# A change to a kernel

A Trainium2 kernel in Tile. Each change is traced through the code before it is run; then its result is given, and at the end why.

## The inputs

From the reference program:

~~~python
D_MODEL = 1024
BATCH = 1
SEQ = 512
DEPTH = 1
HEAD_DIM = 64
N_DIFF_HEADS = (D_MODEL // 2) // (2 * HEAD_DIM)
N_DIL_HEADS = (D_MODEL // 2) // HEAD_DIM
DIFF_WIDTH = N_DIFF_HEADS * 2 * HEAD_DIM
DIL_WIDTH = N_DIL_HEADS * HEAD_DIM
MIX_WIDTH = DIFF_WIDTH + DIL_WIDTH
D_FF = 256 * ((8 * D_MODEL // 3 + 255) // 256)
DILATED_CONFIGS = ((128, 1), (512, 4), (2048, 16))
NUM_BUCKETS = 32
MAX_DISTANCE = 2048
N_BIAS_COLS = 2 * N_DIFF_HEADS + N_DIL_HEADS
Q_BLOCK = 128
EPS = 1e-6
kernel_name = 'hybrid_diffattn_dilated_macaron'
_drawn_inputs = setup_inputs
def setup_inputs(seed: int = 0) -> dict:
    key = jax.random.key(seed)
    ks = jax.random.split(key, 20)
    f32 = jnp.float32
    nrm = lambda k, shape, scale: jax.random.normal(k, shape, f32) * scale
    gain = lambda k, shape: 1.0 + 0.05 * jax.random.normal(k, shape, f32)
    return {
        'x': jax.random.normal(ks[0], (BATCH, SEQ, D_MODEL), f32),
        'ffn1_norm': gain(ks[1], (DEPTH, D_MODEL)),
        'ffn1_w_gate': nrm(ks[2], (DEPTH, D_MODEL, D_FF), D_MODEL ** -0.5),
        'ffn1_w_up': nrm(ks[3], (DEPTH, D_MODEL, D_FF), D_MODEL ** -0.5),
        'ffn1_w_down': nrm(ks[4], (DEPTH, D_FF, D_MODEL), D_FF ** -0.5),
        'mix_norm': gain(ks[5], (DEPTH, D_MODEL)),
        'w_in': nrm(ks[6], (DEPTH, D_MODEL, 3 * MIX_WIDTH), D_MODEL ** -0.5),
        'lambda_q1': nrm(ks[7], (DEPTH, HEAD_DIM), 0.1),
        'lambda_k1': nrm(ks[8], (DEPTH, HEAD_DIM), 0.1),
        'lambda_q2': nrm(ks[9], (DEPTH, HEAD_DIM), 0.1),
        'lambda_k2': nrm(ks[10], (DEPTH, HEAD_DIM), 0.1),
        'subln_gain': gain(ks[11], (DEPTH, 2 * HEAD_DIM)),
        'w_out': nrm(ks[12], (DEPTH, MIX_WIDTH, D_MODEL), MIX_WIDTH ** -0.5),
        'ffn2_norm': gain(ks[13], (DEPTH, D_MODEL)),
        'ffn2_w_gate': nrm(ks[14], (DEPTH, D_MODEL, D_FF), D_MODEL ** -0.5),
        'ffn2_w_up': nrm(ks[15], (DEPTH, D_MODEL, D_FF), D_MODEL ** -0.5),
        'ffn2_w_down': nrm(ks[16], (DEPTH, D_FF, D_MODEL), D_FF ** -0.5),
        'rel_bias': nrm(ks[17], (NUM_BUCKETS, N_BIAS_COLS), 0.3),
        'final_norm': gain(ks[18], (D_MODEL,)),
    }
def setup_inputs(seed=0):
    import zlib
    import numpy as np
    out = dict(_drawn_inputs(seed))
    spreads = {}
    factors = {'lambda_k1': 25.056,
     'lambda_q2': 27.944,
     'lambda_k2': 42.028,
     'ffn2_norm': 3.125,
     'lambda_q1': 8.0,
     'mix_norm': 3.91}
    for name, (base, spread) in spreads.items():
        noise = np.random.default_rng([zlib.crc32(name.encode()), seed]).standard_normal(out[name].shape)
        drawn = base * np.exp(spread * noise) if base else spread * noise
        out[name] = __import__('jax').numpy.asarray(drawn.astype(out[name].dtype))
    for name, factor in factors.items():
        out[name] = (out[name] * factor).astype(out[name].dtype)
    return out
~~~

## The kernel

This version passes the check below. Parts that the changes do not touch are left out, as marked.

~~~python
import heapq
import math
from contextlib import ExitStack
import numpy as np
import concourse.bacc as _bacc
import concourse.bass as bass
import concourse.tile as _tile
from concourse import mybir
from concourse._compat import with_exitstack
from concourse.bass_utils import run_bass_kernel_spmd as _run
from concourse.masks import make_identity
F32 = mybir.dt.float32
# ... lines 13 to 17 left out
P = 128
S = 512
D = 1024
FF = 2816
KD = D // P
JF = FF // P
HD = 64
NQ = S // P
EPS = 1e-6
LAM0 = 0.8 - 0.6 * math.exp(-0.3 * 0)
NB = 32
MAXD = 2048
RL = 640
BIG = 1.0e30
LAM_MAX = 1.0e30
WARM = 7
DIRECT = (0, 7)
EARLY = (5, 3)
PAIRED = (6, 4)
PLAIN = 6
SEVEN = (("a11", "w", "b11"), ("s3", "z", "t3"), ("s2", "x", "t2"), ("a12", "w", "b21"),
         ("s1", "y", "t1"), ("a22", "x", "t4"), ("s4", "y", "b22"))
LAST_SEVEN = SEVEN[:4] + (SEVEN[5], SEVEN[4], SEVEN[6])
# ... lines 41 to 46 stand in the diff
PLACE = 1024 + 64
F32_MAX = 3.4028234e38
# ... lines 49 to 54 stand in the diff
    nc = tc.nc
    V, A, G, T = nc.vector, nc.scalar, nc.gpsimd, nc.tensor
    ctx.enter_context(tc.manual_schedule(engines={mybir.EngineType.PE}))
    cp = ctx.enter_context(tc.tile_pool(name="cp", bufs=1))
    sl = ctx.enter_context(tc.tile_pool(name="sl", bufs=1))
    tp = ctx.enter_context(tc.tile_pool(name="tp", bufs=2))
    wp = ctx.enter_context(tc.tile_pool(name="wp", bufs=3))
    sp = ctx.enter_context(tc.tile_pool(name="sp", bufs=4))
    pp = ctx.enter_context(tc.tile_pool(name="pp", bufs=4, space=PSUM))
    dp = ctx.enter_context(tc.tile_pool(name="dp", bufs=1, space=DRAM))
    def slot(i, nm, dt=F32):
        return sl.tile([P, S], dt, tag=f"slot{i}", name=nm)
    def mm_bank(nm):
        return pp.tile([P, S], F32, tag="mm", name=nm, bufs=4)
    cp.tile([P, 96], F32, tag="pad", name="pad")
    xh = [cp.tile([P, S], F32R, tag=f"xh{k}", name=f"xh{k}") for k in range(KD)]
    xl = [cp.tile([P, S], F32R, tag=f"xl{k}", name=f"xl{k}") for k in range(KD)]
# ... lines 72 to 74 left out
    x = [None] + [cp.tile([P, S], F32, tag=f"x{k}", name=f"x{k}")[:] for k in range(1, KD)]
    x0 = sp.tile([P, S + 4 * KD + 1], F32, tag="x0", name="x0", bufs=1)
    sm = x0[:, S:]
    x[0] = x0[:, :S]
    w_all = wp.tile([P, 6 * PLACE], F32R, tag="w", name="w", bufs=1)
# ... lines 80 to 84 left out
    def load_w(src, nm, n=1024, shift=0):
        raw = wp.tile([P, 1024], F32, tag="raw", name=f"raw_{nm}")
        nc.sync.dma_start(raw[:, :n], src)
        return (raw, *w_place(shift))
    def split_w(raw, h, l, a, b):
        A.copy(h[:, a:b], raw[:, a:b])
        V.tensor_tensor(l[:, a:b], raw[:, a:b], h[:, a:b].bitcast(F32), op=ALU.subtract)
    def get_w(src, nm, n=1024, shift=0):
        raw, h, l = load_w(src, nm, n, shift)
        split_w(raw, h, l, 0, n)
        return h, l
    def mm3(po, wh, wl, mh, ml, first, last, on=False):
        T.matmul(po, wh, mh, start=first, stop=False, skip_group_check=on)
        T.matmul(po, wh, ml, start=False, stop=False, skip_group_check=on)
        T.matmul(po, wl, mh, start=False, stop=last, skip_group_check=on)
    def gain(norm, k):
        return sm[:, norm * KD + k:norm * KD + k + 1]
    def split_x(k, norm, h, l, both=False):
# ... lines 103 to 108 left out
        V.scalar_tensor_tensor(l[:], x[k], g, h[:].bitcast(F32), op0=ALU.mult, op1=ALU.subtract)
    def early_x(nm):
        return ([slot(28 + k, f"eh{nm}{k}", F32R) for k in range(KD)],
                [slot(36 + k, f"el{nm}{k}", F32R) for k in range(KD)])
# ... lines 113 to 118 left out
            G.tensor_tensor(sq[:], sq[:], t[:], op=ALU.add)
    def rsqrt_steps(v, n, nm):
        yi = sp.tile([P, n], I32, tag=f"yi{n}", name=f"yi_{nm}", bufs=2)
        t = sp.tile([P, n], F32, tag=f"yt{n}", name=f"yt_{nm}", bufs=2)
        y = yi[:].bitcast(F32)
        def guess():
            V.tensor_single_scalar(yi[:], v.bitcast(I32), 1, op=ALU.logical_shift_right)
            V.tensor_scalar(yi[:], yi[:], -1.0, float(0x5F3759DF), op0=ALU.mult, op1=ALU.add)
        def newton():
            V.scalar_tensor_tensor(t[:], y, -0.5, y, op0=ALU.mult, op1=ALU.mult)
            V.tensor_tensor(t[:], t[:], v, op=ALU.mult)
            V.scalar_tensor_tensor(y, t[:], 1.5, y, op0=ALU.add, op1=ALU.mult)
        return y, [guess, newton, newton, newton]
    def rsqrt_small(v, n, nm):
        y, steps = rsqrt_steps(v, n, nm)
        for f in steps:
            f()
# ... lines 136 to 142 stand in the diff
            v = sp.tile([P, NQ], F32, tag="nv", name=f"nv_{nm}", bufs=1)
            V.tensor_scalar_add(v[:], ps[:, :NQ], EPS)
            y = rsqrt_small(v[:], NQ, nm)
            col = res["col"] = sp.tile([P, NQ], F32, tag="rcol", name=f"rcol_{nm}", bufs=1)
            V.tensor_copy(col[:], y)
            dg = res["dg"] = tp.tile([P, S], F32, tag="ptb", name=f"dg_{nm}")
            for i in range(NQ):
                V.tensor_scalar_mul(dg[:, i * P:(i + 1) * P], ident[:], col[:, i:i + 1])
        def spread():
            pb = pp.tile([P, S], F32, tag="s", name=f"bc_{nm}", bufs=2)
            T.matmul(pb[:], ones_m[:], res["dg"][:], start=True, stop=True)
            bc = res["bc"] = cp.tile([P, S], F32, tag="rbc", name=f"rbc_{nm}")
            V.tensor_copy(bc[:], pb[:])
        return means, spread
    def ffn(wgu, wst, wd, wdg, n0, n1, norm, early, res, nm, hooks, ended, first=None,
# ... lines 158 to 169 stand in the diff
                bc = res["bc"]
                V.tensor_tensor(t1[:], pg[:], bc[:], op=ALU.mult)
                A.activation(t1[:], t1[:], AF.Silu)
                t2 = tp.tile([P, S], F32, tag="ob", name=f"t2{nm}{j}")
                V.tensor_tensor(t2[:], pu[:], bc[:], op=ALU.mult)
                V.tensor_tensor(t1[:], t2[:], t1[:], op=ALU.mult)
            else:
                A.activation(t1[:], pg[:], AF.Silu)
                V.tensor_tensor(t1[:], pu[:], t1[:], op=ALU.mult)
            activated(j, t1)
        def normed_x(p):
            for k in (2 * p, 2 * p + 1):
                n = slot(8 + k, f"nx{nm}{k}")
                nx.append(n)
                V.scalar_tensor_tensor(n[:], x[k], gain(norm, k), res["bc"][:],
                                       op0=ALU.mult, op1=ALU.mult)
                A.copy(xh[k][:], n[:])
                V.tensor_tensor(xl[k][:], n[:], xh[k][:].bitcast(F32), op=ALU.subtract)
        def t_places():
            rows = [tp.tile([P, 5 * HS], F32R, tag=f"pr{p % 2}", name=f"tt{nm}{p}")
                    for p in range(4)]
            more = tp.tile([P, 12 * HS], F32R, tag="tx", name=f"tx{nm}", bufs=1)
# ... lines 192 to 232 stand in the diff
        for j in range(PLAIN + 8, JF, 2):
# ... lines 234 to 240 stand in the diff
                ops.append((u, o))
                starts.append(now)
                now += PLAIN_STEP if u[0] == "p" else STEP
        starts.append(now)
        def rows(u):
            if u[0] == "d":
                return wdg[u[1], u[2]], wdg[u[1], u[2] + 1]
            return [wst[u[1] + i - n1][int(u[0] == "u")] for i in range(2)]
# ... lines 249 to 256 stand in the diff
            return PAIR_SLOTS[(u[1] - PLAIN) // 2 % 4][o:o + 2]
        sums, raws, second, made, half, g, hs = {}, {}, {}, {}, [], {}, {}
        def weight_sums(u):
            r0, r1 = rows(u)
            a11, a21, a22 = r0[:, :512], r1[:, :512], r1[:, 512:]
            sums[u] = []
            for i, (a, b) in enumerate(((a21, a22), (a11, a21))):
                t = slot(sum_slots(u)[i], f"s{2 * i + 1}{nm}{'_'.join(map(str, u))}")
# ... lines 265 to 270 stand in the diff
            for a in whole:
                t = wp.tile([P, 1024], F32, tag="raw", name=f"raw{len(raws[u])}{nm}{u[0]}")
                nc.sync.dma_start(t[:, :a.shape[-1]], a)
                raws[u].append(t)
        def source(t):
            u, o = ops[t]
            r0 = raws[u][0]
            if o[0] == "p":
                return r0[:, :PLAIN * P]
            return {"a11": r0[:, :512], "a12": r0[:, 512:], "a22": raws[u][-1][:, :512],
                    "s1": sums[u][0][:], "s3": sums[u][1][:], "s2": second.get(u),
                    "s4": second.get(u)}[o[0]]
        def total(t):
            u, o = ops[t]
            r0 = raws[u][0]
            if o[0] == "s2":
                s2 = second[u] = tp.tile([P, S], F32, tag="ob", name=f"s2{nm}{t}")[:]
                V.tensor_tensor(s2, sums[u][0][:], r0[:, :512], op=ALU.add)
            else:
                V.tensor_tensor(second[u], r0[:, 512:], second[u], op=ALU.add)
        def high(t):
            u, o = ops[t]
# ... lines 293 to 296 left out
            else:
                if not half:
                    h, l = w_place(ODD)
                    half.extend([(h[:, :512], l[:, :512]), (h[:, 512:], l[:, 512:])])
                    if t and ops[t - 1][1][0] == "p":
                        half.pop(0)
                made[t] = half.pop(0)
            A.copy(made[t][0], source(t))
        def low(t):
            h, l = made[t]
            V.tensor_tensor(l, source(t), h.bitcast(F32), op=ALU.subtract)
        def moving(u, block):
            if u[0] == "d":
                return [hs[PLAIN + 8 * u[1] + 2 * p][block] for p in range(4)]
            if block[0] == "b":
                k, c = int(block[1]) - 1, (left, right)[int(block[2]) - 1]
                return [(xh[2 * p + k][:, c], xl[2 * p + k][:, c]) for p in range(4)]
            i = ("t1", "t3", "t4", "t2").index(block)
            c = slice(i * HS, (i + 1) * HS)
            return [(th[p][i] if p == 3 else th[p][:, c], tl[p][:, c]) for p in range(4)]
        events, count = [], [0]
        def at(time, rank, f, *a):
            count[0] += 1
            heapq.heappush(events, (time, rank, count[0], f, a))
        def put(time, f, *a):
            at(time, 0, f, *a)
        def run(until):
            while events and events[0][0] <= until:
                _, _, _, f, a = heapq.heappop(events)
                f(*a)
        def add(o, a, b):
            V.tensor_tensor(o, a, b, op=ALU.add)
        def mul(o, a, b):
            V.tensor_tensor(o, a, b, op=ALU.mult)
        def less(o, a, b):
            V.tensor_tensor(o, a, b, op=ALU.subtract)
        def stt(o, a, f, b, op1):
            V.scalar_tensor_tensor(o, a, f, b, op0=ALU.mult, op1=op1)
        def product(t):
            u, o = ops[t]
            h, l = made.pop(t)
            if o[0] == "p":
                m = u[1]
                po = mm_bank(f"pd{nm}{m}")
                for k in range(PLAIN):
                    c = slice(k * P, (k + 1) * P)
                    mm3(po[:], h[:, c], l[:, c], ah[k][:], al[k][:], k == 0, k == PLAIN - 1)
                put(starts[t + 1], stt, x[m], po[:], 0.5, x[m], ALU.add)
                return
            if t == begin[u]:
                made[u] = {}
                for b, tag in zip("wxyz", bank_tags(u)):
                    made[u][b] = pp.tile([P, S], F32, tag=tag, name=f"p{b}{u[0]}{nm}{t}",
                                         bufs=4 if tag == "mm" else 2)[:, :HS]
            banks = made[u]
            seeded = o[0] not in ("a11", "s3")
            if t == 0 or ops[t - 1][1][0] == "p":
                T.matmul(banks[o[1]][:, :P], h[:, :P], moving(u, o[2])[0][0][:, :P],
                         start=True, stop=False, skip_group_check=True)
            for p, mv in enumerate(moving(u, o[2])):
                c = slice(p * P, (p + 1) * P)
                mm3(banks[o[1]], h[:, c], l[:, c], *mv, not seeded and p == 0, p == 3, seeded)
            if o[0] == "a11":
                at(starts[t + 1], -1, A.copy, banks["x"], banks["w"])
            elif o[0] == "s2":
                at(starts[t + 1], -1, A.copy, banks["y"], banks["x"])
            elif u[0] == "d":
                down_step(starts[t + 1], u, o[0], banks)
            else:
                pair_step(starts[t + 1], u, o[0], banks)
# ... lines 367 to 373 stand in the diff
            p7 = (sq if u[0] == "u" else res["bc"])[:, left]
            def silu(r, c, p, scale=1.0):
# ... lines 376 to 390 stand in the diff
                    put(t, add, res["bc"][:, right], py, p7)
                elif o == "a22":
                    put(t, add, p7, px, p7)
# ... lines 394 to 403 stand in the diff
                    put(t, mul, g0[:, left], pw, g0[:, left])
                elif o == "s1":
                    put(t, add, sq[:, right], py, p7)
                elif o == "a22":
                    put(t, add, sq[:, left], px, p7)
                    put(t, stt, g1[:], sq[:], -1.0, g1[:], ALU.mult)
                elif o == "s4":
                    put(t, mul, g0[:, right], py, g0[:, right])
                    kept(j, t - STEP, t - 3 * STEP, t)
        def kept(j, t1, t0, t2):
            g0, g1 = g[j][0], g[j][1]
            def cast(o, a):
                A.copy(o, a)
            def rest(o, a, h):
                V.tensor_tensor(o, a, h.bitcast(F32), op=ALU.subtract)
            def parts(t, h, l, a):
                put(t, cast, h, a)
                put(t + STEP, rest, l, a, h)
            if j < PLAIN:
                for r, t in ((1, t1), (0, t2)):
                    h = ah[j + r] = slot(j + r, f"ah{nm}{j + r}", F32R)
                    l = al[j + r] = slot(JF + j + r, f"al{nm}{j + r}", F32R)
                    parts(t + STEP, h[:], l[:], g[j][r][:])
                return
            places = [lambda n=n, i=i: slot(i, f"h{n}{nm}{j}", F32R)
                      for n, i in enumerate(PAIR_SLOTS[(j - PLAIN) // 2 % 4])]
            t = {}
            def b11():
                t["b"] = places[0]()
                A.copy(t["b"][:, left], g0[:, left])
            def b2():
                t["h2"] = places[1]()
                A.copy(t["h2"][:], g1[:])
# ... lines 437 to 439 left out
            def t0_parts():
                t["h0"] = places[3]()
                A.copy(t["h0"][:], g0[:])
# ... lines 443 to 445 left out
            def t1_parts():
                t["h1"] = places[5]()
                A.copy(t["h1"][:], g1[:])
            def t1_rest():
                t["l1"] = places[6]()
                rest(t["l1"][:], g1[:], t["h1"][:])
                b = hs[j] = {"b11": (t["b"][:, left], t["b"][:, right])}
                for n, i, c in (("b21", 2, left), ("b22", 2, right), ("t1", 0, left),
                                ("t3", 0, right), ("t4", 1, left), ("t2", 1, right)):
                    b[n] = t[f"h{i}"][:, c], t[f"l{i}"][:, c]
            put(t0 + STEP, b11)
            put(t0 + 2 * STEP, lambda: rest(t["b"][:, right], g0[:, left], t["b"][:, left]))
            put(t1 + STEP, b2)
            n = max(t1, t2)
            put(n, less, g0[:, left], g0[:, left], g0[:, right])
            put(n + STEP, b2_rest)
            put(n + STEP, less, g0[:, right], g1[:, right], g0[:, right])
            at(n + 2 * STEP, 0.5, t0_parts)
# ... lines 464 to 470 stand in the diff
            _, group, m = u
            pw, px, py, pz = (banks[b] for b in "wxyz")
            p7 = res["bc"][:, left]
            x0_, x1_ = x[m], x[m + 1]
            if o == "s3":
                put(t, A.copy, p7, pz)
                for c in (left, right):
                    put(t + STEP, stt, x1_[:, c], p7, -0.5, x1_[:, c], ALU.add)
            elif o == "a12":
                put(t, stt, x0_[:, left], pw, 0.5, x0_[:, left], ALU.add)
            elif o == "s1":
                put(t, stt, x1_[:, right], py, -0.5, x1_[:, right], ALU.add)
            elif o == "a22":
                put(t, stt, x1_[:, left], px, -0.5, x1_[:, left], ALU.add)
            else:
                put(t, stt, x0_[:, right], py, 0.5, x0_[:, right], ALU.add)
            if last is not None and u == units[-1]:
# ... lines 488 to 494 stand in the diff
                    at(starts[t] - 2 * PLAIN_STEP, 1, load, u)
                    at(starts[t] - 3 * STEP, 3, high, t)
                    at(starts[t] - 2 * STEP, 2.5, low, t)
                else:
                    if t == begin[u]:
                        if u != units[0]:
                            time, s0 = starts[t] - 14 * STEP, sum_slots(u)
                            if s0 in seen:
                                time = max(time, starts[begin[seen[s0]] + 2])
# ... lines 504 to 513 stand in the diff
                    at(starts[t] - 4 * STEP, 3, high, t)
                    if o[0] == "a11" and t and ops[t - 1][1][0] != "p":
                        at(starts[t] - 2 * STEP, 0.5, low, t)
                    else:
                        at(starts[t] - 3 * STEP, 2.5, low, t)
                at(starts[t], 4, product, t)
# ... lines 520 to 547 stand in the diff
            else:
# ... lines 549 to 555 stand in the diff
                        o = kk * 256 + c * P
                        mm3(pt[:], wh[:, o:o + P], wl[:, o:o + P], mv[0][k][:], mv[1][k][:],
                            k == 0, k == KD - 1)
                    if (j, k) in hooks:
# ... lines 560 to 575 stand in the diff
    G.memset(ones_d[:], 1.0 / D)
    A.copy(one[:], ones_d[:])
    warm = pp.tile([P, S], F32, tag="s", name="warm", bufs=2)
    for i in range(WARM):
        T.matmul(warm[:, :P], ones_m[:], ones_m[:], start=True, stop=True)
    heads = [[mm_bank(f"p{c}a{j}") for c in "gu"] for j in range(2)]
    sqts = {}
    early = early_x("a")
    def add_square(k):
        V.tensor_tensor(sq[:], sq[:], sqts[k][:], op=ALU.add)
    with tc.manual_schedule(engines={mybir.EngineType.DVE, mybir.EngineType.Activation}):
        for t in range(4):
            raw = wp.tile([P, 1024], F32, tag="raw", name=f"raw_f{t}")
            h, l = w_place()
            for kk in range(2):
                k = 2 * t + kk
                if k == 0:
# ... lines 593 to 596 left out
                for c0, c1 in pieces:
                    nc.sync.dma_start(raw[:, c0:c1], wf[t, :, c0:c1])
                split_x(k, 0, early[0][k], early[1][k], k == 0)
                for c0, c1 in pieces:
                    split_w(raw, h, l, c0, c1)
                if k == 0:
                    square_x(0)
                else:
                    sqts[k] = slot(4 + k, f"sqt{k}")
# ... lines 606 to 608 left out
                for j in range(2):
                    for c in range(2):
                        o = kk * 512 + (2 * j + c) * P
                        mm3(heads[j][c][:], h[:, o:o + P], l[:, o:o + P],
                            early[0][k][:], early[1][k][:], k == 0, k == KD - 1)
        add_square(KD - 1)
# ... lines 615 to 626 left out
    def bias_rows():
        oh, rb, ac = bias_in
        bv = tp.tile([P, 1280], F32, tag="pr1", name="bv")[:16, :RL]
        for c0 in (0, 320):
            pb = pp.tile([P, S], F32, tag="s", name=f"pbias{c0}", bufs=2)
            T.matmul(pb[:16, :320], rb, oh[:, c0:c0 + 320], start=True, stop=True)
            V.tensor_tensor(bv[:, c0:c0 + 320], ac[:, c0:c0 + 320], pb[:16, :320],
                            op=ALU.subtract)
        nc.gpsimd.dma_start(dt_[:], bv)
    def strip(h, i):
        b = slot(8 + i, f"strip{h}")
# ... lines 638 to 641 left out
    n1 = {}
    means, spread = rstd("n1", n1)
    means()
    def squared(m, t, put):
        if m == 1:
            put(t + STEP, A.activation, sq[:], x[m], AF.Square)
# ... lines 648 to 650 left out
            sqt[0] = tp.tile([P, S], F32, tag="ptb", name=f"sqd{m}")
            A.activation(sqt[0][:], x[m], AF.Square)
        put(t + STEP, square)
        put(t + 2 * STEP, lambda: V.tensor_tensor(sq[:], sq[:], sqt[0][:], op=ALU.add))
    def to_mixer(m, t, put):
        g = gain(1, m)
        put(t + STEP, lambda: A.activation(xh[m][:], x[m], AF.Copy, scale=g))
        squared(m, t, put)
        put(t + 2 * STEP, lambda: V.scalar_tensor_tensor(xl[m][:], x[m], g, xh[m][:].bitcast(F32),
                                                  op0=ALU.mult, op1=ALU.subtract))
    ffn(wgu1, wst1, wd1, wdg1, EARLY[0], PAIRED[0], 0, early, n1, "a", {(2, 2): spread}, to_mixer,
# ... lines 662 to 665 left out
    V.tensor_tensor(lp, lt[:, 0:2, :], lt[:, 2:4, :], op=ALU.mult)
    ls = sp.tile([P, 2], F32, tag="lme", name="ls", bufs=1)
    V.reduce_sum(ls[:], lp, axis=AX.X)
    A.activation(ls[:], ls[:], AF.Exp)
    V.tensor_tensor(nlam[:], ls[:, 1:2], ls[:, 0:1], op=ALU.subtract)
    V.tensor_scalar_add(nlam[:], nlam[:], -LAM0)
    V.tensor_tensor(keep[:], nlam[:], nlam[:], op=ALU.subtract)
# ... lines 673 to 678 left out
    V.tensor_scalar(kap_eps[:], kap[:], EPS, kap[:], op0=ALU.mult, op1=ALU.mult)
    V.tensor_scalar(kap_top[:], kap[:], F32_MAX, kap[:], op0=ALU.mult, op1=ALU.mult)
    V.tensor_scalar_mul(sub8[:], sm[:, 4 * KD:4 * KD + 1], 1.0 - LAM0)
    plan = ["v0", "q0", "q1", "v1", "q2", "q3", "q4", "v2", "q5", "q6", "v3", "q7"]
    v_end = [8 * plan.index(f"v{u // 2}") + 8 for u in range(8)]
    at = {}
    def put(t, rank, f, *a):
        at.setdefault(t, []).append((rank, f, a))
    units, chunks = [], []
    held = {}
    def unit(src, nm, shift=0):
        units.append((src, nm, 1024, shift))
        return len(units) - 1
    loaded, ready, later = {}, {}, []
    def load(n):
        if n < len(units) and n not in loaded:
            loaded[n] = load_w(*units[n])
            ready[n] = loaded[n][1:]
    def high(n, c):
        raw, h, l = loaded[n]
        A.copy(h[:, c:c + 512], raw[:, c:c + 512])
    def low(n, c):
        raw, h, l = loaded[n]
        V.tensor_tensor(l[:, c:c + 512], raw[:, c:c + 512], h[:, c:c + 512].bitcast(F32),
                        op=ALU.subtract)
    def prep(n, now=False):
        if n >= len(units):
            return
        load(n)
        for c in (0, 512):
            if now:
                split_w(*loaded[n], c, c + 512)
            else:
                later.append((lambda c=c: high(n, c), lambda c=c: low(n, c)))
    def ahead(n):
        prep(n + 2)
        load(n + 3)
        return ready[n]
    vt = {}
    def v_chunks(qr):
        vi, hf = qr // 2, qr % 2
        us = [unit(wv[qr, c], f"v{qr}{c}", WIDE) for c in range(2)]
        st = {}
        def chunk(c):
# ... lines 723 to 728 left out
            wh, wl = ready[us[kh]]
            xs = slice(i * P, (i + 1) * P)
            if c == 0:
                T.matmul(po[:, :P], xh[0][:, xs], wh[:, :P], start=True, stop=True)
            for k in range(4 * kh, 4 * kh + 4):
                o = (k % 4) * 256
                T.matmul(po, xh[k][:, xs], wh[:, o:o + 256], start=k == 0, stop=False)
                T.matmul(po, xl[k][:, xs], wh[:, o:o + 256], start=False, stop=False)
                T.matmul(po, xh[k][:, xs], wl[:, o:o + 256], start=False, stop=k == KD - 1)
            if kh == 1:
                if hf == 0:
                    vt[vi, i] = slot(vi * 4 + i, f"v{vi}{i}")
                A.activation(vt[vi, i][:, hf * 256:hf * 256 + 256], po, AF.Copy,
# ... lines 742 to 746 left out
    lo, hi = slice(0, 64), slice(64, 128)
    def qk_chunks(u):
        us = [unit(wqk[u, hf], f"qk{u}{hf}") for hf in range(2)]
        st = {}
        def chunk(k):
# ... lines 752 to 754 left out
            wh, wl = ahead(us[k // 4]) if k % 4 == 0 else ready[us[k // 4]]
            for c, pt in ((0, st["pq"]), (1, st["pk"])):
                o = (k % 4) * 256 + c * P
                mm3(pt[:], wh[:, o:o + P], wl[:, o:o + P], xh[k][:], xl[k][:],
                    k == 0, k == KD - 1)
        def tiles():
            b0 = 31 + (u % 2) * 6
            qk[u] = [slot(b0 + i, f"{n}{u}", F32R)
                     for i, n in enumerate(("q0", "q1", "k0", "k1", "l0", "l1"))]
            return qk[u]
        def scaled():
            tq = st["tq"] = slot(28, f"tq{u}")
            tk = st["tk"] = slot(30, f"tk{u}")
            V.scalar_tensor_tensor(tq[:], st["pq"][:], -(HD ** -0.5), held["bc"][:],
                                   op0=ALU.mult, op1=ALU.mult)
            V.tensor_tensor(tk[:], st["pk"][:], held["bc"][:], op=ALU.mult)
            return tq, tk
        def evac_q():
            q0, q1, k0, k1, l0, l1 = tiles()
            tq, tk = scaled()
            A.copy(k0[lo, :], tk[lo, :])
            A.copy(k1[hi, :], tk[hi, :])
            A.copy(q0[lo, :], tq[lo, :])
            A.copy(q1[hi, :], tq[hi, :])
        def evac_k():
# ... lines 780 to 785 left out
            for a, b, kx, lx in ((lo, hi, k0, l0), (hi, lo, k1, l1)):
                V.tensor_tensor(lx[a, :], tk[a, :], kx[a, :].bitcast(F32), op=ALU.subtract)
                other_half(lx, a, b)
            for a, b, qx in ((lo, hi, q0), (hi, lo, q1)):
                V.tensor_tensor(qx[b, :], tq[a, :], qx[a, :].bitcast(F32), op=ALU.subtract)
        def evac_now():
            q0, q1, k0, k1, l0, l1 = tiles()
            tq, tk = scaled() if u != 7 else (st["tq"], st["tk"])
            for a, b, qx, kx, lx in ((lo, hi, q0, k0, l0), (hi, lo, q1, k1, l1)):
                A.copy(qx[a, :], tq[a, :])
                V.tensor_tensor(qx[b, :], tq[a, :], qx[a, :].bitcast(F32), op=ALU.subtract)
                A.copy(kx[a, :], tk[a, :])
                A.copy(kx[b, :], tk[a, :])
                V.tensor_tensor(lx[a, :], tk[a, :], kx[a, :].bitcast(F32), op=ALU.subtract)
            for a, b, lx in ((lo, hi, l0), (hi, lo, l1)):
                A.copy(lx[b, :], lx[a, :].bitcast(F32))
# ... lines 802 to 805 left out
        elif u in DIRECT:
# ... lines 807 to 810 left out
        return [lambda k=k: chunk(k) for k in range(KD)]
    mh, ml = [None] * KD, [None] * KD
    def attention(u, s):
        diff = u < 4
        st = {}
        def begin():
            st["b"] = [strip(2 * u + m, (u % 2) * 2 + m) for m in range(2)]
            st["pr"] = [tp.tile([P, 1280], F32, tag=f"pr{m}", name=f"pr{u}{m}") for m in range(2)]
            t = sp.tile([P, 9, NQ], F32, tag="mx", name=f"small{u}", bufs=3)
            for i, n in enumerate(("mx", "ls", "rl")):
                st[n] = t[:, 2 * i:2 * i + 2, :]
            for i, n in enumerate(("cc", "cs", "ss")):
                st[n] = t[:, 6 + i, :]
        def score(m, i):
# ... lines 825 to 828 left out
            ps = pp.tile([P, S], F32, tag="s", name=f"sc{u}{m}{i}", bufs=2)
            qi = slice(i * P, (i + 1) * P)
            T.matmul(ps[:, :n], qs[:, qi], ks[:, :n], start=True, stop=False)
            T.matmul(ps[:, :n], qs[:, qi], ls[:, :n], start=False, stop=True)
            pi = st["pr"][m][:, OFF[i]:OFF[i] + w]
            V.tensor_tensor_reduce(out=pi, in0=ps[:, :w], in1=st["b"][m][:, w - 1::-1],
# ... lines 835 to 838 left out
        def combine(i):
            V.reciprocal(st["rl"][:, :, i:i + 1], st["ls"][:, :, i:i + 1])
            if diff:
                c = st["cc"][:, i:i + 1]
                V.scalar_tensor_tensor(c, st["ls"][:, 0, i:i + 1], nlam[:],
                                       st["rl"][:, 1, i:i + 1], op0=ALU.mult, op1=ALU.mult)
                ri = slice(OFF[i], OFF[i] + (i + 1) * P)
                p0, p1 = st["pr"]
                V.scalar_tensor_tensor(p0[:, ri], p1[:, ri], c, p0[:, ri],
                                       op0=ALU.mult, op1=ALU.add)
        def turn(m, i):
            w = (i + 1) * P
            pt = pp.tile([P, S], F32, tag="t", name=f"pt{u}{m}{i}", bufs=2)
# ... lines 852 to 854 left out
            ptb = tp.tile([P, S], F32, tag="ptb", name=f"ptb{u}{m}{i}", bufs=2)
            if (u, m, i) == (6, 1, NQ - 1):
                V.tensor_copy(ptb[:, :w], pt[:, :w])
            else:
                A.copy(ptb[:, :w], pt[:, :w])
# ... lines 860 to 952 left out
    def wo_mm(m, ks):
        wh, wl = ready[wo_units[m]]
# ... lines 955 to 975 left out
    with tc.manual_schedule(engines={mybir.EngineType.PE, mybir.EngineType.DVE,
                                     mybir.EngineType.Activation}):
# ... lines 978 to 1015 left out
    def last(t, o, put):
        left, right = slice(0, HS), slice(HS, S)
# ... lines 1018 to 1030 left out
    def final_means(hh):
        ps = pp.tile([P, S], F32, tag="mm", name=f"st_n4{hh}", bufs=4)
# ... lines 1033 to 1072 left out
    n3 = {}
# ... lines 1074 to 1078 left out
_OUT_SHAPE = [D, S]
# ... lines 1080 to 1087 left out
def _shape_constants():
# ... lines 1089 to 1092 left out
    mult = ((d <= 128) * 1 + (d % 4 == 0) * 1 + (d % 16 == 0) * 1) * ok
# ... lines 1094 to 1097 left out
def kernel(x, ffn1_norm, ffn1_w_gate, ffn1_w_up, ffn1_w_down, mix_norm, w_in,
# ... lines 1099 to 1152 left out
    args = [nc.dram_tensor(n + "_dram", arrays[n].shape, mybir.dt.from_np(arrays[n].dtype),
                           kind="ExternalInput").ap() for n in _INS]
    args.append(nc.dram_tensor("out_0_dram", _OUT_SHAPE, F32, kind="ExternalOutput").ap())
# ... lines 1156 to 1159 left out
~~~

## The check

Each version is built for the chip and then run in the instruction-level simulator with its race detector on. The run must end, and the outputs must be finite and agree with the reference within bounds. A version can fail by a data race, a semaphore race, a deadlock, NaN or inf, wrong values, a read of memory that it has not written, or a refusal by the build. The simulator fills memory that was never written with NaN and refuses most reads of bytes that still belong to an earlier tile. Tile gives a tile its slot at its first write; tiles of one tag take their slots in the order in which the code first writes them, while other ready work may be reordered; a deadlock over slots is found when the kernel is built.

## Change 1, to the kernel above

~~~diff
--- before.py
+++ after.py
@@ -41,6 +41,7 @@
 PAIR_SLOTS = ((6, 7, 16, 17, 18, 19, 20), (28, 29, 30, 31, 32, 33, 21),
               (34, 35, 36, 37, 38, 39, 40), (41, 42, 12, 13, 43, 14, 15))
 GROUP_SUMS = (((8, 9), (10, 11), (8, 9), (10, 11)), ((8, 9), (10, 11), (0, 1), (2, 3)))
+FIRST_SUMS, FIRST_GATES = (20, 21), (41, 42)
 STEP, PLAIN_STEP = 1410, 4080
 HS = S // 2
 ODD, WIDE = 13, 51
@@ -49,6 +50,20 @@
 PSUM = bass.MemoryType.PSUM
 DRAM = bass.MemoryType.DRAM
 OFF = [0, 128, 384, 768]
+FIRST = [("sums", -10000, 1, 0, 0, 0), ("sums", -10000, 1, 1, 0, 0), ("sums", -10000, 1, 0, 0, 1),
+         ("casts", -10000, 1, 0, 0), ("sums", -10000, 1, 1, 0, 1), ("casts", -10000, 1, 1, 0),
+         ("sums", -9000, 1, 2, 0, 0), ("sums", -9000, 1, 3, 0, 0), ("sums", -9000, 1, 2, 0, 1),
+         ("casts", -9000, 1, 2, 0), ("sums", -9000, 1, 3, 0, 1), ("casts", -9000, 1, 3, 0),
+         ("sums", -8000, 1, 0, 1, 0), ("sums", -8000, 1, 1, 1, 0), ("rests", -8000, 1, 0, 0),
+         ("sums", -8000, 1, 0, 1, 1), ("sums", -8000, 1, 1, 1, 1), ("rests", -8000, 1, 1, 0),
+         ("sums", -7000, 1, 2, 1, 0), ("sums", -7000, 1, 3, 1, 0),
+         ("sums", -7000, 1, 2, 1, 1), ("sums", -7000, 1, 3, 1, 1),
+         ("casts", -4200, 1, 0, 1), ("rests", -4000, 1, 2, 0), ("casts", -2700, 1, 1, 1),
+         ("rests", -2700, 1, 3, 0), ("part", -1300, 1, -1, 0), ("casts", -1300, 1, 2, 1),
+         ("casts", 0, 3.5, 3, 1), ("rests", 1410, 2.7, 0, 1), ("rests", 1410, 2.8, 1, 1),
+         ("part", 2820, 3.5, 0, 0),
+         ("rests", 2820, 2.7, 2, 1), ("rests", 4230, 2.6, 3, 1),
+         ("part", 10 * 1410, 2.6, -1, 1), ("part", 19 * 1410, 1, 0, 1)]
 @with_exitstack
 def tile_macaron(ctx: ExitStack, tc, xs, xT, wf, wgu1, wst1, wd1, wdg1, wqk, wv, wo, wgu2, wst2, wd2,
                  wdg2, lams, relb, onehot, addc, out):
@@ -136,7 +151,7 @@
         return y
     def rstd(nm, res):
         def means():
-            ps = pp.tile([P, S], F32, tag="s", name=f"st_{nm}", bufs=2)
+            ps = pp.tile([P, S], F32, tag="t" if nm == "n3" else "s", name=f"st_{nm}", bufs=2)
             for i in range(NQ):
                 T.matmul(ps[:, i:i + 1], sq[:, i * P:(i + 1) * P], ones_d[:, 0:1],
                          start=True, stop=True)
@@ -158,12 +173,17 @@
             bias=None, last=None):
         eh, el = early
         ah, al, due = [None] * JF, [None] * JF, []
-        nx, th, tl = [], [], []
+        nx, th, tl, held_parts = [], [], [], {}
         def activated(j, t):
             h = ah[j] = slot(j, f"ah{nm}{j}", F32R)
             l = al[j] = slot(JF + j, f"al{nm}{j}", F32R)
-            A.copy(h[:], t[:])
-            V.tensor_tensor(l[:], t[:], h[:].bitcast(F32), op=ALU.subtract)
+            parts = (lambda: A.copy(h[:], t[:]),
+                     lambda: V.tensor_tensor(l[:], t[:], h[:].bitcast(F32), op=ALU.subtract))
+            if j >= n0 - 1:
+                held_parts[j] = parts
+            else:
+                for f in parts:
+                    f()
         def gate(j, pg, pu):
             t1 = tp.tile([P, S], F32, tag="ptb", name=f"t1{nm}{j}")
             if j < n0:
@@ -192,41 +212,37 @@
             tl.extend(t[:, :4 * HS] for t in rows)
             th.extend(more[:, 4 * p * HS:4 * (p + 1) * HS] for p in range(3))
             th.append([t[:, 4 * HS:] for t in rows])
-        def normed_t(p):
-            if p == 0:
+        def t_sums(p, i, q):
+            if not th:
                 t_places()
             t0, t1 = nx[2 * p], nx[2 * p + 1]
             u0, u1 = slice(0, HS), slice(HS, S)
-            V.tensor_tensor(t0[:, u0], t0[:, u0], t0[:, u1], op=ALU.subtract)
-            V.tensor_tensor(t0[:, u1], t1[:, u1], t0[:, u1], op=ALU.subtract)
-            V.scalar_tensor_tensor(t1[:, u1], t1[:, u1], -1.0, t0[:, u0],
-                                   op0=ALU.mult, op1=ALU.subtract)
-            V.scalar_tensor_tensor(t1[:, u0], t1[:, u1], -1.0, t1[:, u0],
-                                   op0=ALU.mult, op1=ALU.subtract)
-            for i, t in enumerate((t0, t1)):
+            if i == 0:
+                o, a, b = ((t0[:, u0], t0[:, u0], t0[:, u1]), (t0[:, u1], t1[:, u1], t0[:, u1]))[q]
+                V.tensor_tensor(o, a, b, op=ALU.subtract)
+            else:
+                o, a, b = ((t1[:, u1], t1[:, u1], t0[:, u0]), (t1[:, u0], t1[:, u1], t1[:, u0]))[q]
+                V.scalar_tensor_tensor(o, a, -1.0, b, op0=ALU.mult, op1=ALU.subtract)
+        def t_casts(p, i):
+            t = nx[2 * p + i]
+            u0, u1 = slice(0, HS), slice(HS, S)
+            if p < 3:
+                A.copy(th[p][:, i * S:(i + 1) * S], t[:])
+            else:
+                for q, u in enumerate((u0, u1)):
+                    A.copy(th[p][2 * i + q], t[:, u])
+        def t_rests(p, i):
+            t = nx[2 * p + i]
+            if p < 3:
                 c = slice(i * S, (i + 1) * S)
-                if p < 3:
-                    A.copy(th[p][:, c], t[:])
-                    V.tensor_tensor(tl[p][:, c], t[:], th[p][:, c].bitcast(F32), op=ALU.subtract)
-                else:
-                    for q, u in enumerate((u0, u1)):
-                        h = th[p][2 * i + q]
-                        A.copy(h, t[:, u])
-                        V.tensor_tensor(tl[p][:, i * S + q * HS:i * S + (q + 1) * HS], t[:, u],
-                                        h.bitcast(F32), op=ALU.subtract)
-        def up(j):
-            wh, wl = up_w[j]
-            pu = ups[j] = pp.tile([P, S], F32, tag="t", name=f"pu{nm}{j}", bufs=2)
-            for k in range(KD):
-                o = k // 2 * P + k % 2 * 4 * P
-                o = slice(o, o + P)
-                mm3(pu[:], wh[:, o], wl[:, o], xh[k][:], xl[k][:], k == 0, k == KD - 1)
-                yield k
-        def up_weights(j):
-            up_w[j] = get_w(wst[j - n1][1], f"su{nm}{j}")
-        ups, up_w = {}, {}
+                V.tensor_tensor(tl[p][:, c], t[:], th[p][:, c].bitcast(F32), op=ALU.subtract)
+            else:
+                for q in range(2):
+                    V.tensor_tensor(tl[p][:, i * S + q * HS:i * S + (q + 1) * HS],
+                                    t[:, q * HS:(q + 1) * HS],
+                                    th[p][2 * i + q].bitcast(F32), op=ALU.subtract)
         left, right = slice(0, HS), slice(HS, S)
-        units = [("g", n1)]
+        units = [("g", n1), ("u", n1)]
         for j in range(n1 + 2, PLAIN + 8, 2):
             units += [("g", j), ("u", j)]
         units += [("p", m) for m in range(5)] + [("d", 0, m) for m in range(0, KD, 2)]
@@ -234,7 +250,14 @@
             units += [("g", j), ("u", j)]
         units += [("p", m) for m in range(5, KD)] + [("d", 1, m) for m in range(0, KD, 2)]
         ops, begin, starts, now = [], {}, [], 0
-        for u in units:
+        pair = units[:2]
+        for o in (SEVEN[i] for i in (0, 3, 1, 2, 4, 5, 6)):
+            for u in pair:
+                begin.setdefault(u, len(ops))
+                ops.append((u, o))
+                starts.append(now)
+                now += STEP
+        for u in units[2:]:
             begin[u] = len(ops)
             seven = LAST_SEVEN if last is not None and u == units[-1] else SEVEN
             for o in (("p",),) if u[0] == "p" else seven:
@@ -249,8 +272,8 @@
         def sum_slots(u):
             if u[0] == "d":
                 return GROUP_SUMS[u[1]][u[2] // 2]
-            if u == units[0]:
-                return PAIR_SLOTS[0][:2]
+            if u in pair:
+                return (PAIR_SLOTS[0][:2], FIRST_SUMS)[u[0] == "u"]
             if u[1] == PLAIN + 8:
                 return GROUP_SUMS[0][u[0] == "u"]
             o = 2 if u[0] == "g" else 4
@@ -265,6 +288,17 @@
                 nc.sync.dma_start(t[:], a)
                 nc.gpsimd.dma_start(t[:], b, accum_op=ALU.add)
                 sums[u].append(t)
+        def load_first():
+            g[n1] = {r: slot(i, f"g{r}{nm}{n1}") for r, i in enumerate(FIRST_GATES)}
+            for u in pair:
+                raws[u] = [wp.tile([P, 1024], F32, tag="raw", name=f"raw0{nm}{u[0]}")]
+                nc.sync.dma_start(raws[u][0][:], rows(u)[0])
+        def load_ends():
+            t = wp.tile([P, 1024], F32, tag="raw", name=f"raw1{nm}")
+            for i, u in enumerate(pair):
+                e = t[:, i * 512:(i + 1) * 512]
+                nc.sync.dma_start(e, rows(u)[1][:, 512:])
+                raws[u].append(e)
         def load(u):
             raws[u] = []
             whole = [wd[u[1]]] if u[0] == "p" else [rows(u)[0], rows(u)[1][:, 512:]]
@@ -367,7 +401,9 @@
         def bank_tags(u):
             seq = [v for v in units if v[0] != "p"]
             n = seq.index(u)
-            return ("mm",) * 4 if n == 0 or n % 2 else ("s", "t", "t", "s")
+            if n % 2 == 0:
+                return ("mm",) * 4
+            return ("t", "s", "s", "t") if n == 1 and last is not None else ("s", "t", "t", "s")
         def pair_step(t, u, o, banks):
             j = u[1]
             pw, px, py, pz = (banks[b] for b in "wxyz")
@@ -376,15 +412,12 @@
                 if r not in g.setdefault(j, {}):
                     g[j][r] = tp.tile([P, S], F32, tag="ptb", name=f"g{r}{nm}{j}")
                 A.activation(g[j][r][:, c], p, AF.Silu, scale=scale)
-            def times_up(r, c):
-                mul(g[j][r][:, c], ups[j + r][:, c], g[j][r][:, c])
             if o == "s3":
                 put(t, A.copy, p7, pz)
             elif u[0] == "g":
                 if o == "a12":
                     if j == n1:
                         put(t, silu, 0, left, pw)
-                        put(t + STEP, times_up, 0, left)
                     else:
                         at(t + STEP, 3.5, silu, 0, left, pw)
                 elif o == "s1":
@@ -394,10 +427,6 @@
                     put(t + 2 * STEP * (j > n1), silu, 1, slice(0, S), res["bc"][:], -1.0)
                 elif o == "s4":
                     put(t, silu, 0, right, py)
-                    if j == n1:
-                        put(t, times_up, 1, slice(0, S))
-                        put(t + STEP, times_up, 0, right)
-                        kept(j, t, t - 2 * STEP, t + STEP)
             else:
                 g0, g1 = g[j][0], g[j][1]
                 if o == "a12":
@@ -464,7 +493,7 @@
             put(n + 2 * STEP, stt, g1[:, right], g1[:, right], -1.0, g0[:, left], ALU.subtract)
             put(n + 2 * STEP, stt, g1[:, left], g1[:, right], -1.0, g1[:, left], ALU.subtract)
             at(n + 3 * STEP, 5, t1_parts)
-            late = STEP * (1 + (j > n1))
+            late = STEP * 2
             at(n + 3 * STEP + late, 1, t0_rest)
             at(n + 4 * STEP + late, 1, t1_rest)
         def down_step(t, u, o, banks):
@@ -488,7 +517,7 @@
                 last(t, o, put)
             elif group == 1 and o in ("a22", "s4"):
                 ended(m + (o == "a22"), t, put)
-        def pipeline():
+        def schedule():
             seen = {}
             for t, (u, o) in enumerate(ops):
                 if o[0] == "p":
@@ -504,10 +533,15 @@
                             seen[s0] = u
                             if u == ("g", PLAIN + 10):
                                 time += STEP
+                            if u in pair:
+                                time = -7.0 * 1360
                             at(time, 1, weight_sums, u)
-                        at(starts[t] - 7 * STEP, 1.5, load, u)
+                        if u not in pair:
+                            at(starts[t] - 7 * STEP, 1.5, load, u)
                     if o[0] in ("s2", "s4"):
-                        if t == begin["u", n1 + 2] + 2:
+                        if u == pair[1] and o[0] == "s2":
+                            at(starts[t] - 5 * STEP, 2.9, total, t)
+                        elif t == begin["u", n1 + 2] + 2:
                             at(starts[t] - 4 * STEP, 0.6, total, t)
                         else:
                             at(starts[t] - 5 * STEP, 2, total, t)
@@ -520,28 +554,30 @@
             if bias is not None:
                 at(starts[begin["p", 5]], 5, bias[0])
                 at(starts[begin["d", 1, 0] + 2], 5, bias[1])
-            up_weights(n1 + 1)
-            for i in range(2):
-                for k in up(n1 + i):
-                    prepared(n1 + i, k)
-                    run((8 * i + k - 15) * 680)
-            run(1 << 40)
+            at(-10880, 1, load_first)
+            at(-2 * 1360, 1, load_ends)
+            for i, (f, *v) in enumerate(FIRST):
+                f = {"sums": t_sums, "casts": t_casts, "rests": t_rests, "part": lambda j, i: held_parts[n0 + j][i]()}[f]
+                at(*v[:2], f, *v[2:])
         j0 = 0
         if first is not None:
             j0 = 2
             due += first
         prepare = {(n0 - 2 + p // 2, 1 + p % 2 * 4): (normed_x, p) for p in range(4)}
-        prepare.update({(n0, 3): (normed_t, 0), (n0, 7): (normed_t, 1),
-                        (n0 + 1, 3): (normed_t, 2), (n0 + 2, 0): (normed_t, 3)})
         def prepared(j, k):
             if (j, k) in prepare:
                 f, p = prepare[j, k]
                 f(p)
+            if j == n0:
+                run((k - 7) * 1360 - 1)
         order = ExitStack()
         for j in range(j0, n1):
             if j == n0:
-                order.enter_context(tc.manual_schedule(engines={mybir.EngineType.SP,
-                                                                mybir.EngineType.Pool}))
+                split = [get_w(wgu[j, hf], f"gu{nm}{j}_{hf}") for hf in range(2)]
+                order.enter_context(tc.manual_schedule(engines={
+                    mybir.EngineType.SP, mybir.EngineType.Pool, mybir.EngineType.DVE,
+                    mybir.EngineType.Activation}))
+                schedule()
             mv = (eh, el) if j < n0 else (xh, xl)
             if j == 2 and first is not None:
                 pg, pu = [pp.tile([P, S], F32, tag="t", name=f"p{c}{nm}2", bufs=2) for c in "gu"]
@@ -549,7 +585,7 @@
                 pg = mm_bank(f"pg{nm}{j}")
                 pu = mm_bank(f"pu{nm}{j}")
             for hf in range(2):
-                wh, wl = get_w(wgu[j, hf], f"gu{nm}{j}_{hf}")
+                wh, wl = split[hf] if j == n0 else get_w(wgu[j, hf], f"gu{nm}{j}_{hf}")
                 for kk in range(4):
                     k = hf * 4 + kk
                     for c, pt in ((0, pg), (1, pu)):
@@ -560,16 +596,14 @@
                         hooks[j, k]()
                         while due and "bc" in res:
                             gate(*due.pop(0))
-                    if (j, k) == (n1 - 1, 5):
-                        up_weights(n1)
+                    if (j, k) == (n0 - 1, 4):
+                        weight_sums(units[0])
                     prepared(j, k)
-                    if (j, k) == (n0, 0):
-                        weight_sums(units[0])
             due.append((j, pg, pu))
             while due and "bc" in res:
                 gate(*due.pop(0))
-        with order, tc.manual_schedule(engines={mybir.EngineType.DVE, mybir.EngineType.Activation}):
-            pipeline()
+        with order:
+            run(1 << 40)
     G.memset(ones_m[:], 1.0)
     few = sp.tile([P, 10], F32, tag="few", name="few", bufs=1)
     ones_d, one, nlam, keep, kap, kap_eps, kap_top, sub8, eps, root = (few[:, i:i + 1] for i in range(10))
~~~

### Trace

Step 1. Hunks in order.
- `FIRST_SUMS`, `FIRST_GATES`: new uses of slots 20, 21, 41, 42.
- `FIRST`: a timed list of sums, casts, rests and held parts.
- `rstd`: the n3 means bank moves from tag "s" to "t".
- `activated`: the casts for j ≥ n0-1 become deferred parts.
- `normed_t` is split into `t_sums`, `t_casts`, `t_rests`; `up` and `up_weights` go.
- `units` gains `("u", n1)`, and the first two units interleave in order 0,3,1,2,4,5,6.
- `sum_slots`, `load_first`, `load_ends`: tags slot and raw.
- `bank_tags`: parity flips, with a special case for ffn2.
- `pair_step`: `times_up` goes; `late` is now 2 STEP.
- `schedule` replaces `pipeline`; `run` is called during j = n0; both w halves are split early; SP, Pool, DVE and Activation are in program order from there.

Step 2. Does the split keep the arithmetic of `normed_t`? The old order was t0u0 = t0u0-t0u1, t0u1 = t1u1-t0u1, t1u1 = -t1u1-t0u0, t1u0 = -t1u1-t1u0. `t_sums` with (i,q) = (0,0),(0,1),(1,0),(1,1) gives these four. In `FIRST`, p=0 runs (0,0), (0,1), cast of half 0, (1,0), (1,1); p=3 does likewise. All 16 sums, 8 casts and 8 rests are present, and each cast precedes its rest. `nx` is complete because `prepare` puts p=3 at (n0-1, 5), ahead of `run` at (n0, 0). The first reader of t0 parts is g s3, op 4 at 5640; its rests end at -2700. The first reader of t1 parts is s2, op 6 at 8460; its last rest is at 4230. This holds.

Step 3. Is every event emitted after its data? `prepared(n0, k)` runs to (k-7)*1360-1: k=0 gives -9521, k=3 -5441, k=5 -2721, k=7 -1. `load_first` at -10880 comes at k=0; the u sums at -9520 come at k=1. `high(0)` at -5640 comes at k=3, and `high(1)` at -4230 at k=4. `load_ends` at -2720 just misses k=5 and comes at k=6; its first reader is op 10 at 6*1410. `held_parts[n0-1]` is set by the gate that ends j = n0-1, before -1300. `held_parts[n0]` is set by the gate ahead of `run(1 << 40)`, and its first part is at 2820.

Step 4. Do the interleaved products keep the banks right? Op 0 is g a11, 1 u a11, 2 g a12, 3 u a12, 4/5 s3, 6/7 s2, 8/9 s1, 10/11 a22, 12/13 s4. a12 now adds to w much earlier, so x must be copied first. `at(starts[t + 1], -1, A.copy, banks["x"], banks["w"])` puts g's copy at starts[1] and u's at starts[2], while a12 comes at starts[2] and starts[3] with rank 4. The y copy follows s2 at starts[7] and starts[8]; the a22 products are ops 10 and 11. Order is kept.

Step 5. Are the written bits set where x and y are seeded by ScalarE? The Trainium skill's PSUM page says a `first_mm` matmul clears the whole bank's bits on the 32-partition quadrants it writes, and that a later matmul without `first_mm` overwrites where a bit is clear.
- g uses four mm banks, last filled by full 512-column pg and pu.
- ffn1 u uses s,t,t,s. x and y take t, last written by the full pg and pu of j=2. The one-column n1 means sit in s, where w and z start afresh.
- ffn2 u uses t,s,s,t. With n3 means moved to t, one s bank holds the full `bc_n3`, and w and z in t start afresh. The other s bank holds whatever used "s" before; its last width is in lines left out. A printed candidate is `ps[:, :n]`, whose n is hidden; only columns below 256 matter.
- The next u, s,t,t,s, finds t bits over 256 columns from w and z.
The tag move and the reversed tags fit each other.

Step 6. Does `p7` collide between g and u? g uses `res["bc"]`, u uses `sq`. The normed_x calls and the gates below n0 have read bc before g s3's copy at starts[5]. g's silu of bc is at starts[11], after both adds. u's product with g1 is at starts[12], g0 right at starts[14]. In `kept`, the mul of g0 right is pushed before `less` at the same time and rank, so the counter keeps them apart. b11 at t-2 STEP reads g0 left, long since multiplied.

Step 7. Rotating tags under program order.
- ptb, two slots: t1(n0-1) is last read at 10*1410, t1(n0) at 19*1410. The next ptb tile is g8's g0 at 19*1410, taking the first; g1 at 22*1410 takes the second. Keeping g[n1] in slots 41 and 42 is what makes room.
- ob, two slots: both seconds live together. g's last read is `low(12)` at 9*1410; g8's total allocates at 11*1410.
- raw, three slots: raw0 g, raw0 u, raw1. g8's load at 7*1410 waits for the s4 totals on DVE at 7 and 8*1410. Those totals wait on no later SP transfer, so there is no cycle.

Step 8. Slots. 41 and 42 belonged to `early`, read only for j < n0; their next owner is j=12, whose parts follow op 56, while g[6] is read until about 20*1410. Slots 20 and 21 hold u sums, last read by `low(9)` at 6*1410; l1 of j=6 takes 20 near 20*1410. Slots 6 and 7 pass from g sums to b11 and b2 after op 8's low. For ffn2, j=4 is below PLAIN and goes to slots 4, 5, 26, 27.

Step 9. Weight places. `w_all` has six places; the body of `w_place` is left out, so three h/l pairs are read from the name. n0's halves take C and A, ops 0-1 B, ops 2-3 C, ops 4-5 A. `high(2)` at -2820 is emitted after k=5, when C's k ≤ 3 products are issued; `high(4)` at 0 comes after k=7. Writes thus follow the reads in program order, and Tile orders overlaps inside a tile.
The op count before the first p turns from 49 to 56 (ffn2: 63 to 70), so `half` is now empty there. An empty `half` takes a fresh place through `if not half`. Whether lines 293 to 296 also clear it cannot be seen; an empty list is safe in both cases.

Step 10. Names and operands. `raws[u][-1][:, :512]` slices a 512-wide view. `begin.setdefault` serves the pair. `units[2:]` keeps the old loop. No GpSimd access to PSUM is added. `times_up` leaves with `ups`, and u's existing branch now does that product and calls `kept`. bank_tags parity: d units start at n=8 instead of 7, and the flipped test still gives mm first.

Step 11. Weighing. No traced step ends in a fault. The riskiest new access is ffn2's seeded x and y in the s banks, closed for one bank by the full-width `T.matmul(pb[:], ones_m[:], res["dg"][:], start=True, stop=True)` together with the tag move, and left to unseen lines for the other. If it fails, it would be by wrong values; next would come a slot deadlock. The forecast is a pass.

Verdict before the run: it passes the check (chance of passing: 75 in 100).

### Result

The version passed the check. It also gave the right result on a Trainium2 chip.

## Why change 1 passed

A near version deadlocked:

~~~text
DeadlockException: Deadlock detected!
Tile raw0ag_872 (needed by I-873, InstDMACopy from kernel.py::301) is waiting for a slot of tag 'raw' of pool 'wp' (bufs=3); all of that tag's slots are held by raw0ag_631, raw0au_633, raw1a_704.
Tile g0a6_802 (needed by I-803, InstActivation from kernel.py::408) is waiting for a slot of tag 'ptb' of pool 'tp' (bufs=2); all of that tag's slots are held by t1a4_603, t1a5_720.
If the tiles on a line above must be live at the same time, raise bufs= for their tag or give some of them another tag.
  line 1182, in kernel: with _tile.TileContext(nc) as tc:
~~~

From that version to this one (the hunks that bear on the fault; 6 others are left out):

~~~diff
--- before.py
+++ after.py
@@ -51,12 +51,18 @@
 DRAM = bass.MemoryType.DRAM
 OFF = [0, 128, 384, 768]
-FIRST = [("sums", -10000, 1, 0, 0), ("sums", -9000, 1, 1, 0), ("rests", -8900, 1, 0, 0),
-         ("sums", -7500, 1, 2, 0), ("rests", -7400, 1, 1, 0), ("sums", -6000, 1, 3, 0),
-         ("rests", -5900, 1, 2, 0), ("rests", -3100, 1, 3, 0), ("part", -2700, 9, -1, 0),
-         ("sums", -1400, 0, 0, 1), ("sums", 1400, 0.2, 1, 1), ("rests", 1400, 0.3, 0, 1),
-         ("part", 1400, 0, 0, 0),
-         ("sums", 2800, 0.3, 2, 1), ("rests", 2800, 0.4, 1, 1), ("sums", 4200, 0.3, 3, 1),
-         ("rests", 4200, 0.4, 2, 1), ("rests", 5600, 0.4, 3, 1),
-         ("part", 11 * 1410, 2.6, -1, 1), ("part", 12 * 1410, 2.6, 0, 1)]
+FIRST = [("sums", -10000, 1, 0, 0, 0), ("sums", -10000, 1, 1, 0, 0), ("sums", -10000, 1, 0, 0, 1),
+         ("casts", -10000, 1, 0, 0), ("sums", -10000, 1, 1, 0, 1), ("casts", -10000, 1, 1, 0),
+         ("sums", -9000, 1, 2, 0, 0), ("sums", -9000, 1, 3, 0, 0), ("sums", -9000, 1, 2, 0, 1),
+         ("casts", -9000, 1, 2, 0), ("sums", -9000, 1, 3, 0, 1), ("casts", -9000, 1, 3, 0),
+         ("sums", -8000, 1, 0, 1, 0), ("sums", -8000, 1, 1, 1, 0), ("rests", -8000, 1, 0, 0),
+         ("sums", -8000, 1, 0, 1, 1), ("sums", -8000, 1, 1, 1, 1), ("rests", -8000, 1, 1, 0),
+         ("sums", -7000, 1, 2, 1, 0), ("sums", -7000, 1, 3, 1, 0),
+         ("sums", -7000, 1, 2, 1, 1), ("sums", -7000, 1, 3, 1, 1),
+         ("casts", -4200, 1, 0, 1), ("rests", -4000, 1, 2, 0), ("casts", -2700, 1, 1, 1),
+         ("rests", -2700, 1, 3, 0), ("part", -1300, 1, -1, 0), ("casts", -1300, 1, 2, 1),
+         ("casts", 0, 3.5, 3, 1), ("rests", 1410, 2.7, 0, 1), ("rests", 1410, 2.8, 1, 1),
+         ("part", 2820, 3.5, 0, 0),
+         ("rests", 2820, 2.7, 2, 1), ("rests", 4230, 2.6, 3, 1),
+         ("part", 10 * 1410, 2.6, -1, 1), ("part", 19 * 1410, 1, 0, 1)]
 @with_exitstack
 def tile_macaron(ctx: ExitStack, tc, xs, xT, wf, wgu1, wst1, wd1, wdg1, wqk, wv, wo, wgu2, wst2, wd2,
@@ -284,5 +290,5 @@
                 sums[u].append(t)
         def load_first():
-            g[n1] = [slot(i, f"g{r}{nm}{n1}") for r, i in enumerate(FIRST_GATES)]
+            g[n1] = {r: slot(i, f"g{r}{nm}{n1}") for r, i in enumerate(FIRST_GATES)}
             for u in pair:
                 raws[u] = [wp.tile([P, 1024], F32, tag="raw", name=f"raw0{nm}{u[0]}")]
~~~

The easiest break is in `silu`: `if r not in g.setdefault(j, {})` takes a new tile of the two-slot tag "ptb" when r is missing. `load_first` now stores a dict, `{r: slot(i, ...)}`, so 0 and 1 are found as keys and the first pair's gates use slots 41 and 42.

The near version stored a list of the two tiles. `0 not in` that list tests elements, not indices, so it is true, and the gate was taken from "ptb". The message names that tile: `g0a6_802`; with `PAIRED[0]` = 6, it is n1's gate. Both slots were held by `t1a4_603` and `t1a5_720`, whose rests stood at 11 * 1410 and 12 * 1410 on the Vector queue. In the passing version the silu stands at 3 * 1410 on the Activation queue; the near version's order of products is not printed. Behind it come the casts that earlier Vector subtractions need, so the rests are never reached. `raw0ag_872` likely waits only as a consequence, its raw tiles' readers being stuck behind the same point.

The rule comes from the code and the message: two slots, two live tiles, and a third needed before either is released. In the passing version g8's first gate asks at 19 * 1410, after the rest at 10 * 1410; its second asks at 22 * 1410, after the one at 19 * 1410.

The dict alone, with the other edits left out, was not run.

The trace in hindsight. Step 7 decided it: "Keeping g[n1] in slots 41 and 42 is what makes room." Its "ptb" times recount correctly. It never tested that `r not in g.setdefault(j, {})` finds keys 0 and 1, the point on which the near version broke.

Step 8 is false in "whose parts follow op 56": u12's s4 is op 55, and `b11` is queued at 56 * 1410 - 2 * 1410, so it comes out right after op 55 and before op 56.

Step 5 left one s bank to unseen lines, and step 9 rested on the hidden `w_place`. The passing simulator run settles neither as a chip rule; the right result on the chip shows no harm in that run.

To carry over. When a tile cache guarded by a membership test is pre-filled, check that the container's `in` tests keys and not elements; otherwise the guard silently takes a slot of the tag that the pre-fill was meant to spare, and an in-order queue can then deadlock on it.
